# Hybrid decoder: gated convolution, forget-gate attention and two convolutional feed-forward blocks

A Trainium2 kernel in Tile, and a series of changes to it. Each change is traced through the code, then its result is given.

The residual stream is eight tiles `x[m]` of 128 features by 1056 columns, and the products in `chain`, `begin` and `product` are made of three matmuls over high and low `F32R` parts, summed in PSUM. `tokenwise` adds a down projection into `x` one quarter of the columns (`ENDS`) at a time, sums the squares into `acc`, and turns them into a per-column factor `out` through the three steps of `rstd_steps`. The scaling and splitting of `x` is put off: `at` runs a function in a given later `tick`, before that tick's jobs, and `job` queues work first in, first out with a ready step and a cost against the tick's room. `ffn` starts with `begin` and `plain` over four quadrants of the normalised input, replaces `x` by sums and differences of quadrants, and then makes each later pair of up projections from seven half-size products in `pair`, while `stream` adds finished units into DRAM. Dependencies between instructions follow the order in which the code issues them, and inside `strict` the tensor, vector and scalar engines also keep that order.

## The inputs

The reference program's inputs, by name, type and shape:

~~~text
x_prompt: float32 [1, 1024, 1024]
x_sample: float32 [1, 32, 1024]
state_conv_a: float32 [1, 1, 2, 1024]
state_ffn_conv: float32 [2, 1, 2, 5632]
cache_k: float32 [1, 128, 16, 64]
cache_v: float32 [1, 128, 16, 64]
cache_logf: float32 [1, 128, 16]
a_norm: float32 [1, 1024]
w_a_in: float32 [1, 1024, 3072]
a_conv_w: float32 [1, 3, 1024]
w_a_out: float32 [1, 1024, 1024]
kv_norm: float32 [1024]
w_kv: float32 [1024, 2064]
b_f: float32 [16]
b_norm: float32 [1, 1024]
w_q: float32 [1, 1024, 1024]
w_o: float32 [1, 1024, 1024]
ffn_norm: float32 [2, 1024]
w_ffn_up: float32 [2, 1024, 5632]
ffn_conv_w: float32 [2, 3, 5632]
w_ffn_down: float32 [2, 2816, 1024]
final_norm: float32 [1024]
~~~

## The kernel

This version passes the check below. Parts that the changes do not touch are left out, as marked.

~~~python
from contextlib import ExitStack, contextmanager
from itertools import zip_longest
import numpy as np
import concourse.bass as bass
import concourse.bacc as bacc
import concourse.tile as tile
from concourse import mybir
from concourse.bass_utils import run_bass_kernel_spmd
from concourse.masks import make_identity
F32 = mybir.dt.float32
BF = mybir.dt.bfloat16
F32R = mybir.dt.float32r
AF = mybir.ActivationFunctionType
OP = mybir.AluOpType
D = 1024
SEQ = 1024
DEC = 32
PAST = 128
HEADS = 16
HD = 64
DFF = 2816
EPS = 1e-6
TT = SEQ + DEC
S0 = SEQ
PAD = 2
TC = TT + PAD
CA = ((0, 384), (384, 768), (768, TT))
LO, HI = slice(0, 64), slice(64, 128)
HALF = ((LO, HI), (HI, LO))
CH = ((0, 352), (352, 704), (704, TT))
HALVES = ((0, TT // 2), (TT // 2, TT))
HB = TT // 2
QB = HB // 2
SIDE = TT // 12
WID = TT + 2 * PAD
ENDS = tuple((i, i + TT // 4) for i in range(0, TT, TT // 4))
NK = D // 128
NF = DFF // 128
NP = HEADS // 2
LATER = tuple(k + i for k in range(NK // 2) for i in (0, NK // 2))
SLOTS = 20
UPSLOTS = 14
NEG = -3.0e38
ORDER = (0, 2, 1, 3)
BANKS = dict(d=(3, 512), s=(2, 1024), o=(1, 512))
UPBANKS = dict(d=(2, 512), p=(3, 1024))
WIDE = ''.join(t * n for t, (n, _) in BANKS.items())
AHEAD = 30
MATMULS = 6
def spread(c, before, less=0):
    cut = [(max(c[0], a), min(c[1], b), i) for i, (a, b) in enumerate(((0, SEQ), (SEQ, TT)), 1)]
    if not before:
        return [(slice(*c), slice(*c))]
    return [(slice(a, b), slice(a + i * before - less, b + i * before - less)) for a, b, i in cut if a < b]
class InOrder:
    def __init__(self, tc, engine):
        self.tc, self.engine = tc, engine
    def __getattr__(self, name):
        f = getattr(self.engine, name)
        return lambda *a, **k: self.tc.keep_in_program_order(f(*a, **k))
class Strict:
    def __init__(self, tc, nc):
        self.nc = nc
        self.tensor, self.vector, self.scalar = (InOrder(tc, e) for e in (nc.tensor, nc.vector, nc.scalar))
    def __getattr__(self, name):
        return getattr(self.nc, name)
class Net:
    def __init__(self, ctx, tc, a):
        self.tc, self.nc, self.a = tc, tc.nc, a
        self.xp = ctx.enter_context(tc.tile_pool(name="xp", bufs=3 * NK))
        self.wp = ctx.enter_context(tc.tile_pool(name="wp", bufs=4))
        self.cp = ctx.enter_context(tc.tile_pool(name="cp", bufs=1))
        self.sm = ctx.enter_context(tc.tile_pool(name="sm", bufs=2))
        self.dr = ctx.enter_context(tc.tile_pool(name="dr", bufs=1, space=bass.MemoryType.DRAM))
        self.wide = True
        self.turn = 0
        self.xd = [[self.dr.tile([128, HB], F32, name=f"xd{m}{i}") for i in range(2)] for m in range(NK)]
        self.last = []
        self.ready = []
        self.jobs, self.due, self.step = [], {}, 0
    @contextmanager
    def strict(self):
        nc, self.nc = self.nc, Strict(self.tc, self.nc)
        yield
        self.nc = nc
    def at(self, steps, fn):
        self.due.setdefault(self.step + steps, []).append(fn)
    def job(self, fn, cost=0.5, wait=0, label=None):
        self.jobs.append((self.step + wait, cost, fn, label))
    def until(self, label):
        while label and any(j[3] == label for j in self.jobs):
            self.jobs.pop(0)[2]()
    def tick(self, room=1.0):
        self.step += 1
        for fn in self.due.pop(self.step, ()):
            fn()
        while self.jobs and room > 0 and self.jobs[0][0] <= self.step:
            _, cost, fn, _ = self.jobs.pop(0)
            fn()
            room -= cost
    def finish(self):
        while self.due:
            self.tick(0)
        for _, _, fn, _ in self.jobs:
            fn()
        self.jobs = []
    def keep(self, name, shape=None, dt=F32):
        return self.xp.tile(shape or [128, TT], dt, name=name, tag="x")
    def slot(self, name, shape=None, dt=F32, tag="slot", bufs=None):
        return self.ph.tile(shape or [128, TT], dt, name=name, tag=tag, **({"bufs": bufs} if bufs else {}))
    def temp(self, name):
        return self.slot(name, None, F32, *self.temps)
    @contextmanager
    def phase(self, bufs, temps=("slot", None), banks=BANKS):
        self.temps, self.banks, self.rtag = temps, banks, ("slot", None) if temps[0] == "slot" else ("rs", 1)
        with (self.tc.tile_pool(name="ph", bufs=bufs) as self.ph,
              self.tc.tile_pool(name="ps", bufs=1, space=bass.MemoryType.PSUM) as self.ps):
            yield
    def spilled(self, m):
        return zip(self.xd[m], (slice(*c) for c in HALVES))
    def spill(self, x, m):
        for d, cs in self.spilled(m):
            self.nc.sync.dma_start(d, x[m][:, cs])
    def load(self, x, m):
        x[m] = self.keep(f"x{m}")
        for d, cs in self.spilled(m):
            self.nc.sync.dma_start(x[m][:, cs], d)
    def bank(self, tag):
        n, w = self.banks[tag]
        return self.ps.tile([128, w], F32, name="pb_" + tag, tag=tag, bufs=n)
    def dbank(self):
        if not self.wide or self.banks is UPBANKS:
            return self.bank("d")
        tag = WIDE[self.turn % len(WIDE)]
        self.turn += 1
        return self.bank(tag)
    def spare(self):
        return "o" if "o" in self.banks else "d"
    def singles(self, but=()):
        tags = [(t, w) for t, (n, w) in self.banks.items() if t not in but for _ in range(n)]
        while True:
            for tag, w in tags[-1:] + tags[:-1]:
                t = self.bank(tag)
                for i in range(0, w, 512):
                    yield t[:, i:i + 512]
    def const(self, name, src, shape):
        t = self.cp.tile(shape, F32, name=name)
        self.nc.sync.dma_start(t, src)
        return t
    def consts(self):
        nc, a = self.nc, self.a
        self.gain = self.const("gain", a["gains"], [128, 6, NK])
        self.kq = self.cp.tile([128, 2, NK], F32, name="kq")
        nc.vector.tensor_copy(self.kq[:, 0], self.gain[:, 2])
        nc.vector.tensor_scalar(self.kq[:, 1], self.gain[:, 3], HD ** -0.5, None, op0=OP.mult)
        self.ident = self.cp.tile([128, 128], F32, name="ident")
        make_identity(nc, self.ident)
        self.ones = self.cp.tile([128, 128], F32, name="ones")
        nc.vector.memset(self.ones, 1.0)
        self.epst = self.cp.tile([128, 1], F32, name="epst")
        nc.vector.memset(self.epst, EPS)
    def staged(self, src, raw=None):
        nc = self.nc
        raw = raw or self.wp.tile([128, NK, 128], F32, name="wraw", bufs=1)
        nc.sync.dma_start(raw, src.rearrange("p (k c) -> p k c", c=128))
        h, l = (self.wp.tile([128, NK, 128], F32R, name=n, tag="w") for n in ("wh", "wl"))
        self.ready.append((h, l))
        yield
        self.nc.scalar.activation(h, raw, AF.Copy)
        yield
        self.nc.vector.tensor_sub(l, raw, h.bitcast(F32))
        yield
    def weights(self, src, gain=None, keep=False, cuts=((0, 8),)):
        nc = self.nc
        raw = self.wp.tile([128, NK, 128], F32, name="wraw", bufs=1)
# ... lines 176 to 183 left out
        h, l = (self.keep(n, [128, NK, 128], F32R) if keep else self.wp.tile([128, NK, 128], F32R, name=n, tag="w")
# ... lines 185 to 189 left out
    def split(self, src, name, gain=None, keep=True, cuts=((slice(0, TT), slice(0, TT)),)):
# ... lines 191 to 200 left out
        return h, l
    def chain(self, ps, w, xs, c, ks=None):
        nc = self.nc
        n = len(xs)
        for i in ks or range(n):
            (xh, xl), (wh, wl) = xs[i], w[i]
            nc.tensor.matmul(ps, wh, xh[:, c[0]:c[1]], start=(i == 0), stop=False)
            nc.tensor.matmul(ps, wh, xl[:, c[0]:c[1]], start=False, stop=False)
            nc.tensor.matmul(ps, wl, xh[:, c[0]:c[1]], start=False, stop=(i == n - 1))
    def start(self, acc, fresh):
        self.acc, self.fresh, self.raws, self.rs = acc, fresh, [], None
    def outer(self, w, xs, cuts):
        ps = [self.dbank()[:, :c[1] - c[0]] for c in cuts]
        for k in range(NK):
            for t, c in zip(ps, cuts):
                self.chain(t, w, xs, c, range(k, k + 1))
        return ps
# ... lines 218 to 235 left out
    def settle(self):
        for r, c in self.rstd(self.acc):
            for t, before in self.raws:
                for p, d in spread(c, before):
                    self.nc.vector.tensor_mul(t[:, d], t[:, d], r[:, p.start - c[0]:p.stop - c[0]])
    def square_add(self, x, acc, m, hurry=False):
        nc = self.nc
        n = x.shape[-1]
        if m == 0:
            nc.scalar.activation(acc, x, AF.Square)
            return lambda: None
        sq = self.temp("sq")[:, :n]
        nc.scalar.activation(sq, x, AF.Square)
        return lambda: (nc.vector if hurry or m == NK - 1 else nc.gpsimd).tensor_add(acc, acc, sq)
    def rstd(self, acc, cuts=CH):
        out = self.rs = self.slot("rstd", None, F32, *self.rtag)
        for c in cuts:
            for _ in self.rstd_steps(acc, out, c):
                pass
            yield out[:, slice(*c)], c
    def rstd_steps(self, acc, out, c, own=False):
        nc = self.nc
        cs, n = slice(*c), (c[1] - c[0]) // SIDE
        def bank():
            return self.bank(self.spare()) if own else self.dbank()
        ps = bank()[:SIDE, :n]
        for i in range(n):
            a = c[0] + i * SIDE
            nc.tensor.matmul(ps[:, i:i + 1], acc[:, a:a + SIDE], self.ones[:, :1], start=True, stop=True)
        e, w, r = (self.sm.tile([SIDE, n], F32, name="n" + k, tag="n" + k, bufs=2) for k in "ewr")
        nc.scalar.activation(e, ps, AF.Sqrt, bias=self.epst[:SIDE], scale=1.0 / D)
        yield
        nc.vector.tensor_scalar(w, ps, -0.5 / D, -0.5 * EPS, op0=OP.mult, op1=OP.add)
        nc.vector.reciprocal(r, e)
        nc.vector.tensor_mul(e, r, r)
        nc.vector.tensor_mul(e, e, w)
        nc.vector.scalar_tensor_tensor(r, e, 1.5, r, op0=OP.add, op1=OP.mult)
        dg = self.diag([SIDE, n, SIDE])
        nc.vector.tensor_mul(dg, self.ident[:SIDE, None, :SIDE].to_broadcast([SIDE, n, SIDE]),
                             r[:, :, None].to_broadcast([SIDE, n, SIDE]))
        yield
        ps = bank()[:, :c[1] - c[0]]
        nc.tensor.matmul(ps, self.ones[:SIDE], dg.rearrange("p n c -> p (n c)"), start=True, stop=True)
        nc.scalar.activation(out[:, cs], ps, AF.Copy)
        yield
    def diag(self, shape):
        return self.temp("dg")[:SIDE, :shape[1] * SIDE].rearrange("p (n c) -> p n c", c=SIDE)
    def tokenwise(self, weight, acts, x, scale, units=(), lag=False):
        g, hurry = len(acts), not units
        banks, wide = self.singles(self.spare()), self.singles()
        acc, out = self.keep("acc"), self.keep("rstd")
        def add(ps, m, c, cs):
            self.nc.vector.tensor_add(x[m][:, cs], x[m][:, cs], ps)
            self.at(1, self.square_add(x[m][:, cs], acc[:, cs], m, hurry))
            if not hurry:
                i = c[0] // HB
                self.nc.sync.dma_start(self.xd[m][i][:, c[0] - i * HB:c[1] - i * HB], x[m][:, cs])
        self.b = {n: [None] * (NK // 2) for n in ("11", "12", "21", "22", "t1", "t2", "t3", "t4")}
        for c in ENDS:
            cs, n = slice(*c), c[1] - c[0]
            early = [next(wide)[:, :n] for _ in range(NK)] if lag and c is ENDS[0] else []
            for m, ps in enumerate(early):
                self.chain(ps, weight(m), acts, c, range(g - 1))
            if c is ENDS[-1]:
                for i, u in enumerate(units):
                    w = self.staged(u, self.keep("wr", [128, NK, 128]) if i else None)
                    next(w)
                    for k in range(2):
                        self.at(3 + 3 * i + k, lambda w=w: next(w))
                for m in range(2 if units else 0):
                    for k, f in enumerate(self.part(x, 0, m)):
                        self.at(NK - 2 + m + k, f)
            for m in range(NK):
                ps = early[m] if early else next(banks)[:, :n]
                self.chain(ps, weight(m), acts, c, range(g - 1, g) if early else None)
                self.tick()
                self.at(1, lambda ps=ps, m=m, c=c, cs=cs: add(ps, m, c, cs))
            steps = self.rstd_steps(acc, out, c, True)
            for k in range(3):
                self.at((2 if c is ENDS[-1] else 3) + k, lambda f=steps: next(f))
            if c is ENDS[-1]:
                self.norm = scale(c, out[:, cs])
            else:
                todo = scale(c, out[:, cs])
                if c is ENDS[-2] and units:
                    todo = [todo[i] for i in LATER]
                for f in todo:
                    self.job(f, 0.45, 9 if c is ENDS[-2] and units else 7)
        for fn in self.due.pop(self.step + 1):
            fn()
        if hurry:
            self.finish()
            for f in self.norm:
                f()
    def part(self, x, i, m):
        n = "21"[m < NK // 2] + "12"[i]
        def high():
            src = x[m][:, slice(*HALVES[i])]
            t = self.b[n][m % (NK // 2)] = (self.slot if n == "12" else self.keep)("b", [128, 2, HB], F32R)
            self.nc.scalar.activation(t[:, 0], src, AF.Copy)
        def low():
            t = self.b[n][m % (NK // 2)]
            self.nc.vector.tensor_sub(t[:, 1], x[m][:, slice(*HALVES[i])], t[:, 0].bitcast(F32))
        return high, low
    def normalise(self, x, gain):
        def one(m, c, r):
            xc = x[m][:, slice(*c)]
            self.nc.vector.scalar_tensor_tensor(xc, xc, self.gain[:, gain, m:m + 1], r, op0=OP.mult, op1=OP.mult)
        def f(c, r):
            return [lambda m=m: one(m, c, r) for m in range(NK)]
        return f
    def result(self, x):
        per = 2
        def some(m, c, r):
            nc, cs, n = self.nc, slice(*c), c[1] - c[0]
            y = self.keep("y", [128, per, n])
            for i in range(per):
                gain = self.gain[:, 5, m + i:m + i + 1]
                if c is ENDS[-1] and m + per < NK:
                    nc.vector.scalar_tensor_tensor(y[:, i], x[m + i][:, cs], gain, r, op0=OP.mult, op1=OP.mult)
                else:
                    nc.scalar.activation(y[:, i], x[m + i][:, cs], AF.Copy, scale=gain)
                    nc.gpsimd.tensor_mul(y[:, i], y[:, i], r)
            nc.sync.dma_start(self.a["o_y"][m:m + per, :, cs].rearrange("m p c -> p m c"), y)
        def f(c, r):
            return [lambda m=m: some(m, c, r) for m in range(0, NK, per)]
        return f
    def resident(self, units):
        ws = [self.weights(u, keep=i > 1) for i, u in enumerate(units)]
        return lambda m: [tuple(t[:, m % 2 * 4 + k] for t in ws[m // 2]) for k in range(4)]
    def halo(self, u, st):
        v = bass.AP(tensor=u.tensor, offset=u.offset, ap=[u.ap[0], [SEQ + PAD, 2], [1, PAD]])
        self.nc.gpsimd.tensor_copy(v, st.rearrange("p (a b) -> p a b", b=2))
    def tail(self, dst, u):
        v = bass.AP(tensor=u.tensor, offset=u.offset + SEQ, ap=[u.ap[0], [PAD + DEC, 2], [1, PAD]])
        self.nc.gpsimd.tensor_copy(dst.rearrange("p (a b) -> p a b", b=2), v)
    def conv(self, u, w):
        y = self.tap(u, w)
        self.taps(y, u, w, 1)
        self.taps(y, u, w, 2)
        return y
    def tap(self, u, w):
        y = self.slot("y", [128, TC])
        self.nc.scalar.activation(y, u[:, 0:TC], AF.Copy, scale=w[:, 0:1])
        return y
    def taps(self, y, u, w, i):
        self.nc.vector.scalar_tensor_tensor(y, u[:, i:i + TC], w[:, i:i + 1], y, op0=OP.mult, op1=OP.add)
    def down(self, units, acts, x, done=None, lag=False):
        for _ in self.down_steps(units, acts, x, done, lag):
            pass
    def down_steps(self, units, acts, x, done=None, lag=False):
        nc, g = self.nc, len(acts)
        tiles, early = {}, {}
        banks = self.singles() if lag else iter(self.dbank, None)
        def wt(i):
            if i // 8 not in tiles:
                tiles[i // 8] = self.weights(units[i // 8])
            h, l = tiles[i // 8]
            return h[:, i % 8], l[:, i % 8]
        def some(m, c, ks=None):
            ps = early.setdefault((m, c), None)
            if ps is None:
                ps = early[m, c] = next(banks)[:, :c[1] - c[0]]
            self.chain(ps, [wt(m * g + k) for k in range(g)], acts, c, ks)
            return ps
        for m in range(2 if lag else 0):
            for c in CH:
                some(m, c, range(g - 1))
        for m in range(NK):
            for c in CH:
                ps = some(m, c, range(g - 1, g) if (m, c) in early else None)
                nc.vector.tensor_add(x[m][:, c[0]:c[1]], x[m][:, c[0]:c[1]], ps)
                if done:
                    done(m, c)
                yield
    def normed(self, x, name, gain, first=False):
        acc = (self.slot if first else self.keep)("acc")
        parts = {}
        def f(m, c=(0, TT)):
            if self.late_square(x[m], acc, m, c):
                return
            parts[m] = self.split(x[m], name, None if gain is None else self.gain[:, gain, m:m + 1],
                                  cuts=[(slice(*c),) * 2 for c in (CH if first and m == 0 else ((0, TT),))])
            if c[0] == 0 or m < NK - 1:
                with self.tc.issue_after(self.high.ins):
                    self.square_add(x[m], acc, m)()
        return f, acc, parts
    def late_square(self, x, acc, m, c):
        if m == NK - 1 and c != (0, TT):
            self.square_add(x[:, c[0]:c[1]], acc[:, c[0]:c[1]], m)()
        return c[1] < TT
    def begin(self, x, early, late):
        k2, b = NK // 2, self.b
        us = [self.slot("u", [128, WID]) for _ in range(2)]
        one, two = (slice(*c) for c in HALVES)
        orders = tuple(range(NK)), LATER
        def made(n, k, src):
            def high():
                near = n in ("t2", "t4") or n == "t3" and k < 2
                t = b[n][k] = (self.keep if near else self.slot)("b", [128, 2, HB], F32R)
                self.nc.scalar.activation(t[:, 0], src, AF.Copy)
            def low():
                t = b[n][k]
                self.nc.vector.tensor_sub(t[:, 1], src, t[:, 0].bitcast(F32))
            return high, low
        def first(k):
            p, q = x[k], x[k + k2]
            self.nc.vector.tensor_sub(p[:, one], p[:, two], p[:, one])
            self.nc.vector.tensor_sub(p[:, two], q[:, two], p[:, two])
        def second(k):
            q = x[k + k2]
            self.nc.vector.tensor_sub(q[:, two], q[:, two], x[k][:, one])
            self.nc.vector.tensor_sub(q[:, one], q[:, two], q[:, one])
        for i in range(2):
            c = HALVES[i]
            ps = [self.bank("p").rearrange("p (q c) -> p q c", q=2) for _ in us]
            for n, m in enumerate(orders[i]):
                if i == 0:
                    for j in range(n + 2 if n == 0 else n + 3, min(n + 4, NK)):
                        for k, f in enumerate(self.part(x, 0, j)):
                            self.at(1 + k, f)
                    if n >= 6:
                        self.norms(x, orders[1][2 * n - 12:2 * n - 10])
                elif n < 2:
                    self.norms(x, orders[1][2 * n + 4:2 * n + 6])
                t = b["21"[m < k2] + "12"[i]][m % k2]
                for p, (h, l) in zip(ps, self.ready):
                    w = (h[:, m], l[:, m])
                    for q in range(2):
                        cq = slice(q * QB, (q + 1) * QB)
                        for z, (f, g) in enumerate(((0, 0), (0, 1), (1, 0))):
                            self.nc.tensor.matmul(p[:, q, :QB], w[f], t[:, g, cq], start=(n == 0 and z == 0),
                                                  stop=(n == NK - 1 and z == 2), skip_group_check=True)
                if i and n == 4 or not i and n == 0:
                    next(early)
                self.tick(0.4)
            for u, p in zip(us, ps):
                if i == 0:
                    self.nc.scalar.activation(u[:, PAD:PAD + HB].rearrange("p (q c) -> p q c", q=2), p[:, :, :QB],
                                              AF.Copy)
                else:
                    for d, q, s in self.cuts():
                        self.nc.scalar.activation(u[:, d], p[:, q, s], AF.Copy)
        self.ready = []
        sums = [(n, k, x[k + d][:, h]) for n, ks, d, h in (
            ("t1", range(k2), 0, one), ("t3", (2, 3), 0, two), ("t2", range(k2), k2, two), ("t3", (0, 1), 0, two),
            ("t4", range(k2), k2, one)) for k in ks]
        for k in range(k2):
            self.job(lambda k=k: first(k), 1.4)
        for k in range(k2):
            self.job(lambda k=k: second(k), 1.4)
        todo = [made(*t) for t in sums]
        for (high, _), (_, low) in zip(todo + [(None, None)], [(None, None)] + todo):
            if high:
                self.job(high, 0)
            if low:
                self.job(low, 0.7)
        self.job(lambda: None, 0, label="sums")
        for f in late(us):
            self.job(f, 1.2)
        return b
    def norms(self, x, ms):
        for m in ms:
            self.at(1, self.norm[m])
        for j, m in enumerate(ms):
            for k, f in enumerate(self.part(x, 1, m)):
                self.at(1 + j + k, f)
    def cuts(self):
        a, n = HB + PAD, SEQ - HB - QB
        return ((slice(a, a + QB), 0, slice(0, QB)), (slice(a + QB, a + QB + n), 1, slice(0, n)),
                (slice(WID - DEC, WID), 1, slice(n, QB)))
    def pipeline(self, n, group, make, down, done):
        acts, pend = [], None
        first = n % group
        groups = [list(range(first))] if first else []
        groups += [list(range(i, i + group)) for i in range(first, n, group)]
        for gi, g in enumerate(groups):
            mine = []
            for j, i in enumerate(g):
                mine.append(make(i))
                if j == 0 and pend and not (gi == len(groups) - 1):
                    down(*pend, None)
                    pend = None
# ... lines 519 to 521 left out
        down(*pend, done)
    def convs(self, state, taps, n):
        t = self.slot("cv", [128, 11, n], F32, "cv", 1)
        st, cw, out = (t[:, i:j].rearrange("p i n -> p (i n)").rearrange("p (n i) -> p n i", n=n)
                       for i, j in ((0, 4), (4, 7), (7, 11)))
        self.nc.sync.dma_start(st, state)
        self.nc.sync.dma_start(cw, taps)
        return st, cw, out
    def mixer(self, x, parts, after):
        a, nc = self.a, self.nc
        xs = [parts[k] for k in range(NK)]
        st, cw, out = self.convs(a["st_a"], a["cw_a"], NK)
        def make(t):
            gc = self.slot("gc")
# ... lines 536 to 541 left out
            self.tail(out[:, t], u)
            y = self.conv(u, cw[:, t])
            gb = self.slot("gb")
            self.unit(a["w_in"][t], xs, gb)
            for p, d in spread((0, TT), PAD, PAD):
                nc.vector.tensor_mul(y[:, d], y[:, d], gb[:, p])
            return self.split(y, "act", keep=False, cuts=spread((0, TT), PAD, PAD))
        def down(gi, acts, after):
            units = a["w_out"][4 * gi:4 * gi + 4]
            if after:
                ws = self.resident(units)
                with self.strict():
                    self.tokenwise(ws, acts, x, after, self.first(0))
            else:
                self.down(units, acts, x)
        self.pipeline(NK, 4, make, down, after)
        nc.sync.dma_start(a["o_conv_a"], out)
    def block(self, src, i):
        t = self.slot("wr", [128, NK // 2, 128], F32, "wr", 5)
        self.nc.sync.dma_start(t, src.rearrange("p (k c) -> p k c", c=128)[:, i * 4:i * 4 + 4])
        return t
    def operand(self, src, keep=False):
        nc, shape = self.nc, [128, 2, NK // 2, 128]
        t = self.keep("wk", shape, F32R) if keep else self.wp.tile(shape, F32R, name="wb", tag="w")
        nc.scalar.activation(t[:, 0], src, AF.Copy)
        nc.vector.tensor_sub(t[:, 1], src, t[:, 0].bitcast(F32))
        return t
    def product(self, ps, w, b, begin=True, end=True):
        nc = self.nc
        for q in range(2):
            cs = slice(q * QB, (q + 1) * QB)
            for k, t in enumerate(b):
                for n, (i, j) in enumerate(((0, 0), (0, 1), (1, 0))):
                    nc.tensor.matmul(ps[:, q, :QB], w[:, i, k], t[:, j, cs], start=(begin and k == 0 and n == 0),
                                     stop=(end and k == len(b) - 1 and n == 2), skip_group_check=True)
    def pair(self, top, low, b, us, near=False):
        u = (self.keep if near else self.slot)("u", [128, WID])
        v = self.slot("u", [128, WID])
        us += [u, v]
        mid = self.slot("mid", [128, HB], F32, "mid", 2)
        a11, a12, a21, a22 = self.block(top, 0), self.block(top, 1), self.block(low, 0), self.block(low, 1)
        s1, s2, s3 = (self.slot("ws", [128, NK // 2, 128], F32, "ws", 3) for _ in range(3))
        banks, ops = {}, {}
        def two(t):
            return t.rearrange("p (q c) -> p q c", q=2)
        m, c11, u3 = two(mid), two(u[:, PAD:PAD + HB]), two(v[:, PAD:PAD + HB])
        def operand(i, src, *sums):
            def add():
                for op, dst, x, y in sums:
                    getattr(self.nc.gpsimd, "tensor_" + op)(dst, x, y)
            def split(keep=False):
                ops[i] = self.operand(src, keep)
            return add, split
        def product(i, bank, n, begin=True):
            def f():
                if begin:
                    banks[bank] = two(self.bank("p"))
                self.product(banks[bank], ops[i], b[n], begin=begin)
            return f
        def got(bank):
            return banks[bank][:, :, :QB]
        return (
            (*operand(0, a11), product(0, "p", "11"), lambda: self.nc.scalar.activation(m, got("p"), AF.Copy)),
            (*operand(1, s2, ("add", s1, a21, a22), ("sub", s2, s1, a11)), product(1, "q", "t2"),
             lambda: self.nc.vector.tensor_add(m, m, got("q"))),
            (*operand(2, a12), product(2, "p", "21", False), lambda: self.nc.scalar.activation(c11, got("p"), AF.Copy)),
            (*operand(3, s3, ("sub", s3, a11, a21)), product(3, "q", "t3"),
             lambda: self.nc.vector.tensor_add(u3, m, got("q"))),
            (*operand(4, s1), product(4, "r", "t1"), lambda: self.late(v, u3, got("r"))),
            (*operand(5, a22), product(5, "q", "t4"), lambda: self.nc.vector.tensor_sub(u3, u3, got("q"))),
            (*operand(6, s2, ("sub", s2, a12, s2)), product(6, "r", "22", False), lambda: self.late(u, m, got("r"))),
        )
    def plain(self, top, low, b, us):
        us += [self.slot("u", [128, WID]) for _ in range(2)]
        raw = [[self.block(src, i) for i in range(2)] for src in (top, low)]
        yield
        w = [[self.operand(t, True) for t in raw[0]]]
        yield
        for j, u in enumerate(us):
            for i in (1, 0):
                ps = self.bank("p").rearrange("p (q c) -> p q c", q=2)
                for k in range(2):
                    self.product(ps, w[j][k], b["12"[k] + "12"[i]], begin=k == 0, end=k == 1)
                    self.tick(3.0)
                    if len(w) < 2:
                        w.append([self.operand(t) for t in raw[1]])
                for d, q, s in self.cuts() if i else ((slice(PAD, PAD + QB), 0, slice(0, QB)),
                                                      (slice(PAD + QB, PAD + HB), 1, slice(0, QB))):
                    self.nc.scalar.activation(u[:, d], ps[:, q, s], AF.Copy)
                yield
    def late(self, dst, src, ps):
        for d, q, s in self.cuts():
            self.nc.vector.tensor_add(dst[:, d], src[:, q, s], ps[:, q, s])
    def first(self, l):
        return [self.a["w_up"][l, i] for i in (0, NF)]
    def ffn(self, l, x, done):
        a, nc = self.a, self.nc
        later = []
        st, cw, out = self.convs(a["st_f"][l], a["cw_f"][l], 2 * NF)
        def act(t, g, v):
            y, into = {}, acts
            def taps(i, u, t):
                self.halo(u, st[:, t])
                self.tail(out[:, t], u)
                y[i] = self.tap(u, cw[:, t])
            def last():
                self.nc.vector.tensor_mul(y[1], y[1], y[0])
                h = (self.slot if t % 2 else self.keep)("acth", dt=F32R)
                low = self.slot("actl", dt=F32R)
                for d, p in spread((0, TT), PAD, PAD):
                    self.nc.scalar.activation(h[:, d], y[1][:, p], AF.Copy)
                    self.nc.vector.tensor_sub(low[:, d], y[1][:, p], h[:, d].bitcast(F32))
                into.append((h, low))
            return [lambda: taps(0, g, t), lambda: self.taps(y[0], g, cw[:, t], 1), lambda: self.taps(y[0], g, cw[:, t], 2),
                    lambda: self.nc.scalar.activation(y[0], y[0], AF.Silu), lambda: taps(1, v, NF + t),
                    lambda: self.taps(y[1], v, cw[:, NF + t], 1), lambda: self.taps(y[1], v, cw[:, NF + t], 2), last]
        acts = []
        for t in range(1, NF):
            if t == 1:
                with self.strict():
                    early = self.plain(a["w_up"][l, 1], a["w_up"][l, NF + 1], self.b, later)
                    b = self.begin(x, early, lambda us: act(0, *us))
                    for _ in early:
                        pass
                    self.until("sums")
                put_off = [j[2] for j in self.jobs] + act(1, *later)
                self.jobs = []
                fill, n, at, many, lag = iter(()), 0, 0, 4 * NK, 8
                continue
            if t % 2 == 0 and t < NF - 2:
                for _ in fill:
                    pass
                fill, acts, n, at = self.stream(a["w_down"][l, t - 2:t], acts), [], many, -lag
            us = []
            for todo in self.pair(a["w_up"][l, t], a["w_up"][l, NF + t], b, us, t == 2):
                for f in todo + tuple(put_off[:2]):
                    f()
                put_off = put_off[2:]
                at += 1
                while n and (many - n) * (14 - lag) < at * many:
                    n -= 1
                    next(fill, None)
            put_off += act(t, *us)
            if t > 2:
                for f in put_off:
                    f()
                put_off = []
            if t % 2:
                lag = 2
        for m in range(NK):
            self.load(x, m)
        units = a["w_down"][l, NF - 4:]
        if done:
            self.down(units, acts, x, done, True)
        else:
            ws = [self.operand(self.block(u, i), n % 2) for n, u in enumerate(units) for i in range(2)]
            with self.strict():
                self.tokenwise(lambda m: [(ws[m][:, 0, k], ws[m][:, 1, k]) for k in range(4)], acts, x,
                               self.result(x), lag=True)
        nc.sync.dma_start(a["o_conv_f"][l], out)
    def stream(self, units, acts):
        nc = self.nc
        for m in range(NK):
            if m % 2 == 0:
                w = self.operand(self.block(units[m // 4], m // 2 % 2))
            ws = [(w[:, 0, m % 2 * 2 + k], w[:, 1, m % 2 * 2 + k]) for k in range(2)]
            for i, d in enumerate(self.xd[m]):
                t = self.slot("xs", [128, HB], F32, "xs", 3)
                for q in range(2):
                    c = ENDS[2 * i + q]
                    ps = self.bank("d")[:, :QB]
                    self.chain(ps, ws, acts, c)
                    nc.scalar.activation(t[:, q * QB:(q + 1) * QB], ps, AF.Copy)
                    if q:
                        nc.gpsimd.dma_start(d, t, accum_op=OP.add)
                    yield
    def masks(self):
        nc = self.nc
        jp = self.keep("jp", [128, 128], mybir.dt.int32)
        nc.gpsimd.iota(jp, pattern=[[1, 128]], base=0, channel_multiplier=-1)
        self.mask = self.slot("mask", [128, SEQ], BF, "mask", 1)
        nc.vector.memset(self.mask, 0.0)
        nc.vector.tensor_scalar(self.mask[:, SEQ - 128:], jp, 0.0, NEG, op0=OP.is_gt, op1=OP.mult)
    def forget(self, xs):
# ... lines 726 to 741 left out
        z = self.keep("z", [H, TT])
        low = self.keep("zl", [H, TT])
        for t in CH:
            n = t[1] - t[0]
            ps = self.bank("s")
            for k, (xh, xl) in enumerate(xs):
                nc.tensor.matmul(ps[:48, :n], w[:, k], xh[:, t[0]:t[1]], start=(k == 0), stop=False)
                nc.tensor.matmul(ps[:48, :n], w[:, k], xl[:, t[0]:t[1]], start=False, stop=(k == NK - 1))
            nc.scalar.activation(low[:, t[0]:t[1]], ps[32:32 + H, :n], AF.Copy)
            nc.vector.tensor_add(z[:, t[0]:t[1]], ps[:H, :n], low[:, t[0]:t[1]])
            nc.vector.tensor_mul(z[:, t[0]:t[1]], z[:, t[0]:t[1]], self.rs[:H, t[0]:t[1]])
        yield
# ... lines 754 to 820 left out
    def scratch(self):
        self.kb, self.qb, self.cb, self.oh, self.ol = (
            self.dr.tile(shape, F32, name=n) for n, shape in (
                ("kbd", [HEADS, 4, TT]), ("qbd", [HEADS, 4, TT]), ("cbd", [HEADS, 4, PAST]),
                ("ohd", [NP, 128, TT]), ("old", [NP, 128, TT])))
    def put(self, dst, src, low=None):
        nc = self.nc
        hi = dst.rearrange("p b (x c) -> p b x c", c=64)[:, :, 0:4:3]
        lo = dst.rearrange("p b (x c) -> p b x c", c=64)[:, :, 1:3]
        v = src.rearrange("p b (x c) -> p b x c", c=64)
        nc.scalar.activation(hi, v, AF.Copy)
        (low or nc.vector).tensor_sub(lo, v, hi.bitcast(F32))
    def stacks(self, h):
        def new(name):
            return self.slot(name, None, F32R, "stk", 4) if h % 3 == 2 else self.keep(name, dt=F32R)
        return {"h": h, **{n: new(n) for n in ("ka", "kb", "qa", "qb")}}
    def fill(self, s, t, c):
        nc, cs, h = self.nc, slice(*c), s["h"]
        self.last.append(nc.sync.dma_start(self.a["o_k"][h // 2][HALF[h % 2][0], cs], t[LO]))
# ... lines 840 to 850 left out
    def rows(self, s):
        for n, src in (("kb", self.kb), ("qb", self.qb)):
            self.nc.sync.dma_start(s[n][64:68].bitcast(F32), src[s["h"]])
# ... lines 854 to 881 left out
    def soften(self, blocks, rows):
        nc = self.nc
        nb = len(blocks)
        st = self.sm.tile([128, 6], F32, name="st", bufs=6)
# ... lines 886 to 922 left out
        def av(b, pt, n):
            for h in range(2):
                for kt in (2 * b, 2 * b + 1):
                    off = (kt - 2 * b) * 256
                    m = min(256, n - off)
                    nc.tensor.matmul(ob[:, 256 - m:], vt[:, kt], pt[:, h * 512 + off:h * 512 + off + m],
                                     start=(kt == 0 and h == 0), stop=(kt == 2 * j + 1 and h == 1),
                                     skip_group_check=True)
# ... lines 931 to 1005 left out
    def order(self, h):
        return tuple(range(4)) if h == HEADS - 1 else ORDER
# ... lines 1008 to 1088 left out
        def keys(h):
            s = self.stacks(h)
            self.heads.append(s)
            s["v"] = self.vs[h // 2]
            yield from dense(a["w_kq"][h], (self.kq[:, 0], self.kq[:, 1]), lambda t, c: self.fill(s, t, c))
        def values(p):
            vp = self.vs[p] = self.slot("vp", [128, NK + 1, 256], F32R, "vp", 2)
            yield from dense(a["w_v"][p], (self.gain[:, 2],), lambda t, c: self.values(p, vp, t, c))
        def outs():
            with self.tc.issue_after(self.last[-3].ins):
                acts = [self.gather(p) for p in range(4)]
            for m in range(NK):
                with self.tc.issue_after(self.last[-1].ins):
                    self.load(x, m)
            self.acts = [self.gather(p) for p in range(4, 6)]
            yield from self.down_steps(a["w_o"][:4], acts, x)
        def mixed(h, vals, n):
            yield from keys(h)
            self.rows(self.heads[h])
            for _ in range(n):
                next(vals, None)
                yield
        half = {}
        def fillers(h):
            if h == HEADS - 1:
                return 3 * NK, outs()
            p = h // 2 + 1
            if p < NP and h % 2 == 0:
                half[p] = values(p)
            n = (4 if h % 2 else 8) if p < NP else 0
            return 12 + n, mixed(h + 1, half.get(p), n)
        def first():
            yield from values(0)
            yield from keys(0)
# ... lines 1123 to 1150 left out
        def put_away(m, c):
            f(m, c)
            if c[1] == TT:
                net.spill(x, m)
# ... lines 1155 to 1160 left out
def cols(v):
    v = np.asarray(v)
    n = v.shape[-1] // 128
    return np.ascontiguousarray(np.moveaxis(v.reshape(v.shape[:-1] + (n, 128)), -1, 0))
def up_units(w):
    w = np.asarray(w)
    m = w.shape[1] // 128
    return np.ascontiguousarray(w.reshape(w.shape[0] // 128, 128, m, 128).transpose(2, 1, 0, 3)).reshape(m, 128, -1)
# ... lines 1169 to 1178 left out
def state(s):
    s = cols(s)
    return np.ascontiguousarray(np.concatenate([np.zeros_like(s), s], axis=1).transpose(0, 2, 1))
# ... lines 1182 to 1206 left out
OUTS = {
# ... lines 1208 to 1210 left out
def kernel(**inputs):
# ... lines 1212 to 1214 left out
    for n, v in ins.items():
        arrays[f"in_{n}"] = v
        args[n] = nc.dram_tensor(f"in_{n}", v.shape, mybir.dt.from_np(v.dtype), kind="ExternalInput").ap()
    for n, shape in OUTS.items():
        args[n] = nc.dram_tensor(f"out_{n}", shape, F32, kind="ExternalOutput").ap()
# ... lines 1220 to 1225 left out
    def tokens(v):
        t = v.reshape(-1, TT).T
        return c(t[:SEQ]), c(t[S0:])
# ... lines 1229 to 1240 left out
~~~

## The check

Each version is built for the chip and then run in the instruction-level simulator with its race detector on. The run must end, and the outputs must be finite and agree with the reference within bounds. A version can fail by a data race (a PSUM bank conflict among them), a semaphore race, a deadlock, NaN or inf, wrong values, a read of memory that it has not written, or a refusal by the build. The simulator fills memory that was never written with NaN and refuses most reads of bytes that still belong to an earlier tile. Tile gives a tile its slot at its first write; tiles of one tag take their slots in the order in which the code first writes them, while other ready work may be reordered; a deadlock over slots is found when the kernel is built.

## Change 1, to the kernel above

~~~diff
--- before.py
+++ after.py
@@ -316,10 +316,7 @@
             if c is ENDS[-1]:
                 self.norm = scale(c, out[:, cs])
             else:
-                todo = scale(c, out[:, cs])
-                if c is ENDS[-2] and units:
-                    todo = [todo[i] for i in LATER]
-                for f in todo:
+                for f in scale(c, out[:, cs]):
                     self.job(f, 0.45, 9 if c is ENDS[-2] and units else 7)
         for fn in self.due.pop(self.step + 1):
             fn()
~~~

In `tokenwise`, the jobs that scale the `ENDS[-2]` columns are now queued in plain order of `m` instead of in the order `LATER`. Two things are to be checked: whether each `x[m]` has its `ENDS[-2]` columns scaled before `part(x, 1, m)` reads that half, and whether the `first(k)` and `second(k)` jobs queued behind them find both halves of `x` fully scaled and already split.

Count the ticks of `tokenwise` as 1 to 32. `ENDS[-2]` ends at 24, so with a wait of 9 its eight jobs are ready at 33. The `ENDS[1]` jobs, ready at 23, went three to a tick and were done at 25. Ticks 33 to 40 are the `self.tick(0.4)` calls of `begin` with `i == 0`, and one job of cost 0.45 uses up that room, so the job for `m` runs at 33 + m. `norms`, first called at `n == 6` before tick 39, places `high` for 0, 4, 1, 5, 2, 6, 3, 7 at 39, 40, 40, 41, 41, 42, 42, 43. The scalings fall at 33, 37, 34, 38, 35, 39, 36, 40, each at least three ticks sooner.

The `first(k)` and `second(k)` jobs are queued after both loops, at step 48. By then `self.norm` has scaled `ENDS[-1]` at 39 to 42, the last `low` of `part(x, 1, 7)` ran at 44, and that of `part(x, 0, 7)` at 38. The matmuls read the `b` copies, so changing `x` in place harms nothing.

Verdict: it passes the check.

Result: the version passed the check.

## Change 2, on top of change 1

~~~diff
--- before.py
+++ after.py
@@ -37,7 +37,6 @@
 NK = D // 128
 NF = DFF // 128
 NP = HEADS // 2
-LATER = tuple(k + i for k in range(NK // 2) for i in (0, NK // 2))
 SLOTS = 20
 UPSLOTS = 14
 NEG = -3.0e38
@@ -425,7 +424,7 @@
         k2, b = NK // 2, self.b
         us = [self.slot("u", [128, WID]) for _ in range(2)]
         one, two = (slice(*c) for c in HALVES)
-        orders = tuple(range(NK)), LATER
+        orders = tuple(range(NK)), tuple(k + i for k in range(k2) for i in (0, k2))
         def made(n, k, src):
             def high():
                 near = n in ("t2", "t4") or n == "t3" and k < 2
@@ -451,10 +450,10 @@
                     for j in range(n + 2 if n == 0 else n + 3, min(n + 4, NK)):
                         for k, f in enumerate(self.part(x, 0, j)):
                             self.at(1 + k, f)
-                    if n >= 6:
-                        self.norms(x, orders[1][2 * n - 12:2 * n - 10])
-                elif n < 2:
-                    self.norms(x, orders[1][2 * n + 4:2 * n + 6])
+                    if n >= 5:
+                        self.norms(x, orders[1][2 * n - 10:2 * n - 8])
+                elif n < 1:
+                    self.norms(x, orders[1][6:8])
                 t = b["21"[m < k2] + "12"[i]][m % k2]
                 for p, (h, l) in zip(ps, self.ready):
                     w = (h[:, m], l[:, m])
@@ -474,9 +473,8 @@
                     for d, q, s in self.cuts():
                         self.nc.scalar.activation(u[:, d], p[:, q, s], AF.Copy)
         self.ready = []
-        sums = [(n, k, x[k + d][:, h]) for n, ks, d, h in (
-            ("t1", range(k2), 0, one), ("t3", (2, 3), 0, two), ("t2", range(k2), k2, two), ("t3", (0, 1), 0, two),
-            ("t4", range(k2), k2, one)) for k in ks]
+        sums = [(n, k, x[k + d][:, h]) for n, d, h in (("t1", 0, one), ("t2", k2, two), ("t3", 0, two), ("t4", k2, one))
+                for k in range(k2)]
         for k in range(k2):
             self.job(lambda k=k: first(k), 1.4)
         for k in range(k2):
@@ -487,10 +485,9 @@
                 self.job(high, 0)
             if low:
                 self.job(low, 0.7)
-        self.job(lambda: None, 0, label="sums")
-        for f in late(us):
-            self.job(f, 1.2)
-        return b
+        for cost, f in late(us):
+            self.job(f, cost)
+        return b, us
     def norms(self, x, ms):
         for m in ms:
             self.at(1, self.norm[m])
@@ -614,12 +611,12 @@
         yield
         w = [[self.operand(t, True) for t in raw[0]]]
         yield
-        for j, u in enumerate(us):
-            for i in (1, 0):
+        for i in (1, 0):
+            for j, u in enumerate(us):
                 ps = self.bank("p").rearrange("p (q c) -> p q c", q=2)
                 for k in range(2):
                     self.product(ps, w[j][k], b["12"[k] + "12"[i]], begin=k == 0, end=k == 1)
-                    self.tick(3.0)
+                    self.tick(2.1)
                     if len(w) < 2:
                         w.append([self.operand(t) for t in raw[1]])
                 for d, q, s in self.cuts() if i else ((slice(PAD, PAD + QB), 0, slice(0, QB)),
@@ -636,7 +633,7 @@
         later = []
         st, cw, out = self.convs(a["st_f"][l], a["cw_f"][l], 2 * NF)
         def act(t, g, v):
-            y, into = {}, acts
+            y = {}
             def taps(i, u, t):
                 self.halo(u, st[:, t])
                 self.tail(out[:, t], u)
@@ -648,22 +645,28 @@
                 for d, p in spread((0, TT), PAD, PAD):
                     self.nc.scalar.activation(h[:, d], y[1][:, p], AF.Copy)
                     self.nc.vector.tensor_sub(low[:, d], y[1][:, p], h[:, d].bitcast(F32))
-                into.append((h, low))
-            return [lambda: taps(0, g, t), lambda: self.taps(y[0], g, cw[:, t], 1), lambda: self.taps(y[0], g, cw[:, t], 2),
-                    lambda: self.nc.scalar.activation(y[0], y[0], AF.Silu), lambda: taps(1, v, NF + t),
-                    lambda: self.taps(y[1], v, cw[:, NF + t], 1), lambda: self.taps(y[1], v, cw[:, NF + t], 2), last]
+                acts.append((h, low))
+            todo = ((1.0, lambda: taps(0, g, t)),
+                    (1.3, lambda: self.taps(y[0], g, cw[:, t], 1)),
+                    (1.3, lambda: self.taps(y[0], g, cw[:, t], 2)),
+                    (0.3, lambda: self.nc.scalar.activation(y[0], y[0], AF.Silu)),
+                    (1.0, lambda: taps(1, v, NF + t)),
+                    (1.3, lambda: self.taps(y[1], v, cw[:, NF + t], 1)),
+                    (1.3, lambda: self.taps(y[1], v, cw[:, NF + t], 2)),
+                    (2.5, last))
+            return todo
         acts = []
         for t in range(1, NF):
             if t == 1:
                 with self.strict():
                     early = self.plain(a["w_up"][l, 1], a["w_up"][l, NF + 1], self.b, later)
-                    b = self.begin(x, early, lambda us: act(0, *us))
+                    b, us = self.begin(x, early, lambda us: act(0, *us))
                     for _ in early:
                         pass
-                    self.until("sums")
-                put_off = [j[2] for j in self.jobs] + act(1, *later)
-                self.jobs = []
-                fill, n, at, many, lag = iter(()), 0, 0, 4 * NK, 8
+                self.finish()
+                for _, f in act(1, *later):
+                    f()
+                fill, n, at, many, lag = iter(()), 0, 0, 4 * NK, 10
                 continue
             if t % 2 == 0 and t < NF - 2:
                 for _ in fill:
@@ -671,18 +674,14 @@
                 fill, acts, n, at = self.stream(a["w_down"][l, t - 2:t], acts), [], many, -lag
             us = []
             for todo in self.pair(a["w_up"][l, t], a["w_up"][l, NF + t], b, us, t == 2):
-                for f in todo + tuple(put_off[:2]):
+                for f in todo:
                     f()
-                put_off = put_off[2:]
                 at += 1
                 while n and (many - n) * (14 - lag) < at * many:
                     n -= 1
                     next(fill, None)
-            put_off += act(t, *us)
-            if t > 2:
-                for f in put_off:
-                    f()
-                put_off = []
+            for _, f in act(t, *us):
+                f()
             if t % 2:
                 lag = 2
         for m in range(NK):
~~~

The change drops `LATER`, starts `norms` a step earlier, reorders `sums`, makes `plain` run its column halves outermost, and runs each `act` as costed jobs or directly instead of through `put_off`. Two things are to be checked: whether every `x[m]` is scaled over `ENDS[-2]` and `ENDS[-1]` before `part(x, 1, m)` splits it, and whether every tile first written in the new order gets a slot that work ahead of it frees.

Count `tokenwise` ticks as 1 to 32. The `ENDS[-2]` jobs are ready at 33 and run one per `self.tick(0.4)`, job `m` at 33 + m. `norms`, at `n >= 5` and then at `n == 0` of the second loop, places `high` for 0, 4, 1, 5, 2, 6, 3, 7 at 38, 39, 39, 40, 40, 41, 41, 42, after jobs at 33, 37, 34, 38, 35, 39, 36, 40; `self.norm[m]` is registered ahead of `high`. The scaling holds.

`keep` draws on tag `x`, `bufs=3 * NK`, 24 slots. When `made` runs, `x` holds 8 and the `b` tiles "11", "21", "22" hold 12. `sums` now writes "t1" through `slot`, then four "t2" through `keep`: 24. Next comes "t3" with k = 0, where `near` is true, and no slot is left.

Each `x[k]` below 4 waits for its own "t3", each `x[k + k2]` for "t4", and each of those activations is this one or stands behind it in strict order. The sixteen `b` tiles are read by every `pair`; the first pair's `product(3, "q", "t3")` needs the tile that waits, and three `p` banks keep later pairs from passing it. The circle is closed, and nothing frees a slot.

Verdict: it deadlocks.

Result: the version deadlocked.

~~~text
DeadlockException: Deadlock detected!
Tile wraw_11850 (needed by I-11851, InstDMACopy from kernel.py::177) is waiting for a slot of tag 'wraw' (without tag= or offset=, a tile's tag is its name) of pool 'wp' (bufs=1); all of that tag's slots are held by wraw_11746.
Tile b_3971 (needed by I-3972, InstActivation from kernel.py::59) is waiting for a slot of tag 'x' of pool 'xp' (bufs=24); all of that tag's slots are held by b_3408, b_3430, b_3501, b_3503, b_3528, b_3551, b_3570, b_3586, b_3620, b_3641, b_3666, b_3686, b_3935, b_3962, b_3965, b_3968, x0_99, x1_100, x2_101, x3_102, x4_103, x5_104, x6_105, x7_106.
Tile pb_p_4137 (needed by I-4138, InstMatmult from kernel.py::569) is waiting for a slot of tag 'p' of pool 'ps' (bufs=3); all of that tag's slots are held by pb_p_3899, pb_p_3976, pb_p_4106.
[cut]
~~~

## Change 3, to the kernel above

~~~diff
--- before.py
+++ after.py
@@ -424,7 +424,7 @@
         if m == NK - 1 and c != (0, TT):
             self.square_add(x[:, c[0]:c[1]], acc[:, c[0]:c[1]], m)()
         return c[1] < TT
-    def begin(self, x, early, late):
+    def begin(self, x, early):
         k2, b = NK // 2, self.b
         us = [self.slot("u", [128, WID]) for _ in range(2)]
         one, two = (slice(*c) for c in HALVES)
@@ -490,9 +490,7 @@
                 self.job(high, 0)
             if low:
                 self.job(low, 0.7)
-        self.job(lambda: None, 0, label="sums")
-        for f in late(us):
-            self.job(f, 1.2)
+        self.pending = us
         return b
     def norms(self, x, ms):
         for m in ms:
@@ -622,7 +620,7 @@
                 ps = self.bank("p").rearrange("p (q c) -> p q c", q=2)
                 for k in range(2):
                     self.product(ps, w[j][k], b["12"[k] + "12"[i]], begin=k == 0, end=k == 1)
-                    self.tick(3.0)
+                    self.tick(2.1)
                     if len(w) < 2:
                         w.append([self.operand(t) for t in raw[1]])
                 for d, q, s in self.cuts() if i else ((slice(PAD, PAD + QB), 0, slice(0, QB)),
@@ -660,13 +658,12 @@
             if t == 1:
                 with self.strict():
                     early = self.plain(a["w_up"][l, 1], a["w_up"][l, NF + 1], self.b, later)
-                    b = self.begin(x, early, lambda us: act(0, *us))
+                    b = self.begin(x, early)
                     for _ in early:
                         pass
-                    self.until("sums")
-                put_off = [j[2] for j in self.jobs] + act(1, *later)
-                self.jobs = []
-                fill, n, at, many, lag = iter(()), 0, 0, 4 * NK, 8
+                self.finish()
+                put_off = [f for i, us in enumerate((self.pending, later)) for f in act(i, *us)]
+                fill, n, at, many, lag = iter(()), 0, 0, 4 * NK, 12
                 continue
             if t % 2 == 0 and t < NF - 2:
                 for _ in fill:
@@ -674,9 +671,9 @@
                 fill, acts, n, at = self.stream(a["w_down"][l, t - 2:t], acts), [], many, -lag
             us = []
             for todo in self.pair(a["w_up"][l, t], a["w_up"][l, NF + t], b, us, t == 2):
-                for f in todo + tuple(put_off[:2]):
+                for f in todo + tuple(put_off[:t - 1]):
                     f()
-                put_off = put_off[2:]
+                put_off = put_off[t - 1:]
                 at += 1
                 while n and (many - n) * (14 - lag) < at * many:
                     n -= 1
~~~

The activation work of the first two `ffn` units moves wholly into `put_off`, which drains by `t - 1` entries per product, while `plain` ticks with less room and `lag` starts at 12. Two things are to be checked: whether both `last` calls have filled `acts` before `stream` first multiplies by it, and whether the `u` tiles held longer leave slots for the tiles first written after them.

Both `act` calls happen at `t == 1`, so `into` is the very list that `stream` receives at `t == 2`. Together they give 16 entries, with `last` at 8 and 16. Pair 2 takes one entry in each of its 7 products; pair 3 takes two, so entry 16 runs in its fifth product. `at` starts at -12 and is 0 there, and `(many - n) * (14 - lag) < at * many` reads 0 < 0. The first `next(fill)` comes in the sixth product, when `acts` has both units.

For tag `slot` stands `UPSLOTS = 14`. "t1" and two "t3" hold 6, and four `u` make 10; the four "12" end with the fifth product of `plain`, before the first "t1". Entries 3, 7, 11 and 15 are the last readers of the four `u`. At entry 16 there live 6, `v` of pair 2, `u` and `v` of pair 3, one `actl`, two `y`, and the new `acth` and `actl`: 14. Entry 21 meets 14 again, with three `act` tiles and two `y`. In tag `x`, 22 `b` tiles, the near `u` and the first `acth` make 24 of 24.

Verdict: it passes the check.

Result: the version passed the check.

## Change 4, on top of change 3

~~~diff
--- before.py
+++ after.py
@@ -37,7 +37,6 @@
 NK = D // 128
 NF = DFF // 128
 NP = HEADS // 2
-LATER = tuple(k + i for k in range(NK // 2) for i in (0, NK // 2))
 SLOTS = 20
 UPSLOTS = 14
 NEG = -3.0e38
@@ -312,15 +311,12 @@
                 self.at(1, lambda ps=ps, m=m, c=c, cs=cs: add(ps, m, c, cs))
             steps = self.rstd_steps(acc, out, c, True)
             for k in range(3):
-                self.at((2 if c is ENDS[-1] else 3) + k, lambda f=steps: next(f))
+                self.at(1, lambda k=k, f=steps: self.at(1 + k, lambda: next(f)))
             if c is ENDS[-1]:
                 self.norm = scale(c, out[:, cs])
             else:
-                todo = scale(c, out[:, cs])
-                if c is ENDS[-2] and units:
-                    todo = [todo[i] for i in LATER]
-                for f in todo:
-                    self.job(f, 0.45, 9 if c is ENDS[-2] and units else 7)
+                for f in scale(c, out[:, cs]):
+                    self.job(f, 0.45, 6)
         for fn in self.due.pop(self.step + 1):
             fn()
         if hurry:
@@ -428,7 +424,7 @@
         k2, b = NK // 2, self.b
         us = [self.slot("u", [128, WID]) for _ in range(2)]
         one, two = (slice(*c) for c in HALVES)
-        orders = tuple(range(NK)), LATER
+        orders = tuple(range(NK)), tuple(k + i for k in range(k2) for i in (0, k2))
         def made(n, k, src):
             def high():
                 near = n in ("t2", "t4") or n == "t3" and k < 2
@@ -454,10 +450,10 @@
                     for j in range(n + 2 if n == 0 else n + 3, min(n + 4, NK)):
                         for k, f in enumerate(self.part(x, 0, j)):
                             self.at(1 + k, f)
-                    if n >= 6:
-                        self.norms(x, orders[1][2 * n - 12:2 * n - 10])
-                elif n < 2:
-                    self.norms(x, orders[1][2 * n + 4:2 * n + 6])
+                    if n >= 5:
+                        self.norms(x, orders[1][2 * n - 10:2 * n - 8])
+                elif n < 1:
+                    self.norms(x, orders[1][6:8])
                 t = b["21"[m < k2] + "12"[i]][m % k2]
                 for p, (h, l) in zip(ps, self.ready):
                     w = (h[:, m], l[:, m])
~~~

The change drops `LATER`, registers the `rstd_steps` calls through a nested `at`, gives all normalising jobs a wait of 6, and starts `norms` one step earlier. Two things are to be checked: whether the matmuls over `acc` are issued after the `tensor_add` for `m == NK - 1`, and whether `out` is written for a column range before any job or `self.norm` call reads it there.

Let S be the step when a range's loop ends. `add` for `m == 7` is registered for S+1, and the three nested lambdas behind it in the same list. At S+1 `add` registers the `tensor_add` on `acc` for S+2; only afterwards do the lambdas register `next(f)` for S+2, S+3 and S+4. The first `next(f)`, which issues the matmuls over `acc`, therefore stands behind that `tensor_add` in list S+2. For `ENDS[-1]`, `self.due.pop(self.step + 1)` runs the same list while the step is still S, so both land in a fresh list S+1, again in that order.

The third `next(f)` writes `out` at S+4, and the jobs are ready at S+6. For `ENDS[-1]`, S is 32 and the write falls at 35; `norms`, first called at `n == 5`, runs `self.norm` from 38. The `ENDS[-2]` jobs go three to a tick at 30 to 32, before the first `high` of that half at 38. Without `units`, `finish` empties `due` before the leftover jobs and `self.norm`.

Verdict: it passes the check.

Result: the version passed the check.

## Change 5, on top of change 4

~~~diff
--- before.py
+++ after.py
@@ -311,7 +311,7 @@
                 self.at(1, lambda ps=ps, m=m, c=c, cs=cs: add(ps, m, c, cs))
             steps = self.rstd_steps(acc, out, c, True)
             for k in range(3):
-                self.at(1, lambda k=k, f=steps: self.at(1 + k, lambda: next(f)))
+                self.at((2 if c is ENDS[-1] else 3) + k, lambda f=steps: next(f))
             if c is ENDS[-1]:
                 self.norm = scale(c, out[:, cs])
             else:
~~~

The three `rstd_steps` calls are registered directly, starting two steps ahead for `ENDS[-1]` and three steps ahead for the other ranges, with the job wait left at 6. Two things are to be checked: whether the last `next(f)` writes `out` before the first job with wait 6 reads it, and whether the matmuls over `acc` follow its `tensor_add` for `m == NK - 1` in every range.

Let S be the step at which a range's loop ends: 8, 16, 24 and 32. For the first three ranges the `next(f)` calls are due at S+3, S+4 and S+5, and the third issues the `activation` that writes `out[:, cs]`. `self.job(f, 0.45, 6)` makes the first job ready at S+6, so the write is issued one tick ahead of the read. For `ENDS[-1]` the write is due at 36, and `norms`, called from `n == 5` in `begin`, registers `self.norm` for 38 onward. Without `units`, `finish` drains `due` before it runs the leftover jobs, and `self.norm` follows.

`add` for `m == 7` is due at S+1 and registers its `tensor_add` for one step later. In the first three ranges that is S+2, before the first `next(f)` at S+3. In `ENDS[-1]`, `self.due.pop(self.step + 1)` runs `add` while the step is still 32, so the `tensor_add` is due at 33 and the matmuls over `acc` at 34. Each sum of squares is complete when it is read.

Verdict: it passes the check.

Result: the version passed the check.

## Change 6, on top of change 4

~~~diff
--- before.py
+++ after.py
@@ -311,12 +311,12 @@
                 self.at(1, lambda ps=ps, m=m, c=c, cs=cs: add(ps, m, c, cs))
             steps = self.rstd_steps(acc, out, c, True)
             for k in range(3):
-                self.at(1, lambda k=k, f=steps: self.at(1 + k, lambda: next(f)))
+                self.at((2 if c is ENDS[-1] else 3) + k, lambda f=steps: next(f))
             if c is ENDS[-1]:
                 self.norm = scale(c, out[:, cs])
             else:
                 for f in scale(c, out[:, cs]):
-                    self.job(f, 0.45, 6)
+                    self.job(f, 0.45, 9 if c is ENDS[-2] and units else 7)
         for fn in self.due.pop(self.step + 1):
             fn()
         if hurry:
@@ -420,7 +420,7 @@
         if m == NK - 1 and c != (0, TT):
             self.square_add(x[:, c[0]:c[1]], acc[:, c[0]:c[1]], m)()
         return c[1] < TT
-    def begin(self, x, early):
+    def begin(self, x, early, late):
         k2, b = NK // 2, self.b
         us = [self.slot("u", [128, WID]) for _ in range(2)]
         one, two = (slice(*c) for c in HALVES)
@@ -486,8 +486,9 @@
                 self.job(high, 0)
             if low:
                 self.job(low, 0.7)
-        self.pending = us
-        return b
+        for cost, f in late(us):
+            self.job(f, cost)
+        return b, us
     def norms(self, x, ms):
         for m in ms:
             self.at(1, self.norm[m])
@@ -611,8 +612,8 @@
         yield
         w = [[self.operand(t, True) for t in raw[0]]]
         yield
-        for j, u in enumerate(us):
-            for i in (1, 0):
+        for i in (1, 0):
+            for j, u in enumerate(us):
                 ps = self.bank("p").rearrange("p (q c) -> p q c", q=2)
                 for k in range(2):
                     self.product(ps, w[j][k], b["12"[k] + "12"[i]], begin=k == 0, end=k == 1)
@@ -633,7 +634,7 @@
         later = []
         st, cw, out = self.convs(a["st_f"][l], a["cw_f"][l], 2 * NF)
         def act(t, g, v):
-            y, into = {}, acts
+            y = {}
             def taps(i, u, t):
                 self.halo(u, st[:, t])
                 self.tail(out[:, t], u)
@@ -645,21 +646,28 @@
                 for d, p in spread((0, TT), PAD, PAD):
                     self.nc.scalar.activation(h[:, d], y[1][:, p], AF.Copy)
                     self.nc.vector.tensor_sub(low[:, d], y[1][:, p], h[:, d].bitcast(F32))
-                into.append((h, low))
-            return [lambda: taps(0, g, t), lambda: self.taps(y[0], g, cw[:, t], 1), lambda: self.taps(y[0], g, cw[:, t], 2),
-                    lambda: self.nc.scalar.activation(y[0], y[0], AF.Silu), lambda: taps(1, v, NF + t),
-                    lambda: self.taps(y[1], v, cw[:, NF + t], 1), lambda: self.taps(y[1], v, cw[:, NF + t], 2), last]
+                acts.append((h, low))
+            todo = ((1.0, lambda: taps(0, g, t)),
+                    (1.3, lambda: self.taps(y[0], g, cw[:, t], 1)),
+                    (1.3, lambda: self.taps(y[0], g, cw[:, t], 2)),
+                    (0.3, lambda: self.nc.scalar.activation(y[0], y[0], AF.Silu)),
+                    (1.0, lambda: taps(1, v, NF + t)),
+                    (1.3, lambda: self.taps(y[1], v, cw[:, NF + t], 1)),
+                    (1.3, lambda: self.taps(y[1], v, cw[:, NF + t], 2)),
+                    (2.5, last))
+            return todo
         acts = []
         for t in range(1, NF):
             if t == 1:
                 with self.strict():
                     early = self.plain(a["w_up"][l, 1], a["w_up"][l, NF + 1], self.b, later)
-                    b = self.begin(x, early)
+                    b, us = self.begin(x, early, lambda us: act(0, *us))
                     for _ in early:
                         pass
                 self.finish()
-                put_off = [f for i, us in enumerate((self.pending, later)) for f in act(i, *us)]
-                fill, n, at, many, lag = iter(()), 0, 0, 4 * NK, 12
+                for _, f in act(1, *later):
+                    f()
+                fill, n, at, many, lag = iter(()), 0, 0, 4 * NK, 10
                 continue
             if t % 2 == 0 and t < NF - 2:
                 for _ in fill:
@@ -667,18 +675,14 @@
                 fill, acts, n, at = self.stream(a["w_down"][l, t - 2:t], acts), [], many, -lag
             us = []
             for todo in self.pair(a["w_up"][l, t], a["w_up"][l, NF + t], b, us, t == 2):
-                for f in todo + tuple(put_off[:t - 1]):
+                for f in todo:
                     f()
-                put_off = put_off[t - 1:]
                 at += 1
                 while n and (many - n) * (14 - lag) < at * many:
                     n -= 1
                     next(fill, None)
-            put_off += act(t, *us)
-            if t > 2:
-                for f in put_off:
-                    f()
-                put_off = []
+            for _, f in act(t, *us):
+                f()
             if t % 2:
                 lag = 2
         for m in range(NK):
~~~

The change restores the direct `rstd_steps` timing and waits of 9 and 7, runs column halves outermost in `plain`, and issues `act` work as costed jobs or directly instead of through `put_off`. Two things are to be checked: whether each `x[m]` has its `ENDS[-2]` columns scaled before `part(x, 1, m)` reads them, and whether tiles first written by `act` and `made` get slots freed by earlier work.

Count `tokenwise` ticks as 1 to 32. `ENDS[-2]` ends at 24, so its jobs are ready at 33 and run one per `self.tick(0.4)`, job `m` at 33 + m. `norms` from `n == 5` puts `high` for 0, 4, 1, 5, 2, 6, 3, 7 at 38, 39, 39, 40, 40, 41, 41, 42. The jobs fall at 33, 37, 34, 38, 35, 39, 36, 40, at least two ticks sooner.

Tag `x` has 24 slots: 8 `x` and 12 `b` make 20, the `wk` tiles ending with the sixth product of `plain`. `sums` writes "t1" and "t3" 2, 3 through `slot`, which ends `x[2]` and `x[3]`: 18. Four "t2" and two "t3" make 24; then each "t4" follows a `low` that ends one `x`, down to 22. The first `acth` and the near `u` fill 24, and that `u` ends before unit 2's `acth`.

In tag `slot`, `UPSLOTS = 14`, "12" ends with the third product, before "t1". Six sums and four `u` make 10; `act(0)` and `act(1)` reach 11, pairs 2 and 3 reach 12.

Verdict: it passes the check.

Result: the version passed the check.
